# A change to a kernel

A Trainium2 kernel in Tile for eight cores. Each change is traced through the code before it is run; then its result is given, and at the end why.

## The inputs

From the reference program:

~~~python
D_MODEL = 1024
BATCH = 1
SEQ = 512
DEPTH = 1
HEAD_DIM = 64
BRANCH_WIDTH = D_MODEL // 2
N_BRANCH = 3
CONV_WIDTH = BRANCH_WIDTH
CONV_K = 3
FOX_HEADS = BRANCH_WIDTH // HEAD_DIM
SWA_HEADS = BRANCH_WIDTH // HEAD_DIM
SWA_KV_HEADS = 2
SWA_GROUP = SWA_HEADS // SWA_KV_HEADS
WINDOW = 128
BLOCK = 128
N_BUCKETS = 32
MAX_DISTANCE = WINDOW
MEM_LEN = 256
X_HEADS = 4
X_HEAD_DIM = D_MODEL // X_HEADS
_FF_RAW = -(-8 * D_MODEL // 3)
D_FF = -(-_FF_RAW // 256) * 256
IN_COLS = (3 * CONV_WIDTH + 3 * FOX_HEADS * HEAD_DIM + FOX_HEADS
           + (SWA_HEADS + 2 * SWA_KV_HEADS) * HEAD_DIM + N_BRANCH * D_MODEL)
RMS_EPS = 1e-6
NEG_INF = -1e30
kernel_name = "hybrid_conv_fox_swa_block"
_drawn_inputs = setup_float32
def setup_float32(seed: int = 0) -> dict:
    key = jax.random.key(0)
    ks = jax.random.split(key, 22)
    f32 = jnp.float32
    def nrm(k, shape, scale):
        return scale * jax.random.normal(k, shape, f32)
    def gain(k, shape):
        return 1.0 + 0.1 * jax.random.normal(k, shape, f32)
    return {
        "x": nrm(ks[0], (BATCH, SEQ, D_MODEL), 1.0),
        "mem": nrm(ks[1], (BATCH, MEM_LEN, D_MODEL), 1.0),
        "mix_norm_g": gain(ks[2], (DEPTH, D_MODEL)),
        "w_in": nrm(ks[3], (DEPTH, D_MODEL, IN_COLS), D_MODEL ** -0.5),
        "forget_bias": 4.0 + 0.5 * jax.random.normal(ks[4], (DEPTH, FOX_HEADS), f32),
        "conv_w": nrm(ks[5], (DEPTH, CONV_K, CONV_WIDTH), CONV_K ** -0.5),
        "sink": nrm(ks[6], (DEPTH, SWA_HEADS), 0.5),
        "w_branch": nrm(ks[7], (DEPTH, N_BRANCH, BRANCH_WIDTH, D_MODEL), BRANCH_WIDTH ** -0.5),
        "w_mix_out": nrm(ks[8], (DEPTH, D_MODEL, D_MODEL), D_MODEL ** -0.5),
        "rel_bias": nrm(ks[9], (N_BUCKETS, SWA_HEADS), 0.5),
        "xattn_norm_g": gain(ks[10], (DEPTH, D_MODEL)),
        "mem_norm_g": gain(ks[11], (DEPTH, D_MODEL)),
        "w_xq": nrm(ks[12], (DEPTH, D_MODEL, X_HEADS * X_HEAD_DIM), D_MODEL ** -0.5),
        "w_xkv": nrm(ks[13], (DEPTH, D_MODEL, 2 * X_HEADS * X_HEAD_DIM), D_MODEL ** -0.5),
        "w_xo": nrm(ks[14], (DEPTH, X_HEADS * X_HEAD_DIM, D_MODEL), (X_HEADS * X_HEAD_DIM) ** -0.5),
        "ffn_norm_g": gain(ks[15], (DEPTH, D_MODEL)),
        "w_ffn_gate": nrm(ks[16], (DEPTH, D_MODEL, D_FF), D_MODEL ** -0.5),
        "w_ffn_up": nrm(ks[17], (DEPTH, D_MODEL, D_FF), D_MODEL ** -0.5),
        "w_ffn_down": nrm(ks[18], (DEPTH, D_FF, D_MODEL), D_FF ** -0.5),
        "final_norm_g": gain(ks[19], (D_MODEL,)),
    }
def setup_float32(seed=0):
    import zlib
    import numpy as np
    out = dict(_drawn_inputs(seed))
    spreads = {}
    factors = {'sink': 8.0, 'xattn_norm_g': 5.721, 'mem_norm_g': 3.788}
    for name, (base, spread) in spreads.items():
        noise = np.random.default_rng([zlib.crc32(name.encode()), seed]).standard_normal(out[name].shape)
        drawn = base * np.exp(spread * noise) if base else spread * noise
        out[name] = jnp.asarray(drawn.astype(out[name].dtype))
    for name, factor in factors.items():
        out[name] = (out[name] * factor).astype(out[name].dtype)
    return out
def setup_inputs():
    return {k: jnp.asarray(v).astype(jnp.bfloat16) for k, v in setup_float32(0).items()}
~~~

## The kernel

This version passes the check below. Lines that stand in the diff are not repeated here, as marked.

~~~python
import numpy as np
import concourse.bass as bass
from concourse import mybir
BF = mybir.dt.bfloat16
F16 = mybir.dt.float16
F32 = mybir.dt.float32
AF = mybir.ActivationFunctionType
OP = mybir.AluOpType
AX = mybir.AxisListType.X
AXES = ("core_a", "core_b", "hbm")
EPS = 1e-6
NEG = -1e30
def input_shard_spec():
    return {
        "forget_bias": (None, AXES),
        "conv_w": (None, None, AXES),
        "sink": (None, AXES),
        "rel_bias": (None, AXES),
        "w_ffn_gate": (None, None, AXES),
        "w_ffn_up": (None, None, AXES),
    }
def _bucket(n):
    if n < 16:
        return n
    v = np.float32(np.log(np.float32(n) / np.float32(16))) / np.float32(np.log(8.0)) * np.float32(16)
    return min(16 + int(v), 31)
def _constants():
    c = np.zeros((128, 1280), np.float32)
    c[:, 0:128] = np.eye(128)
    q = np.arange(128)[:, None]
    k = np.arange(128)[None, :]
    c[:, 128:256] = np.where(k <= q, 0.0, NEG)
    for u in range(384):
        d = 255 - u
        if 0 <= d < 128:
            c[_bucket(d), 256 + u] = 1.0
        else:
            c[32, 256 + u] = NEG
    c[1, 640] = -1.0
    c[:, 768:896] = (q % 64 == k % 64)
    c[:, 896:1024] = (q <= k)
    c[:, 1024:1152] = 1.0
    return c
def kernel(tc, ins, outs):
    nc = tc.nc
    out = outs[0]
    V, S, G, T = nc.vector, nc.scalar, nc.gpsimd, nc.tensor
    pid = nc.sync.partition_id()
    import ml_dtypes
    consts = nc.inline_tensor(_constants().astype(ml_dtypes.bfloat16), name="kconsts")
    eye32 = nc.inline_tensor(np.eye(128, dtype=np.float32), name="keye32")
    scratch = nc.dram_tensor("toepl", [128 * 384], BF)
    x = ins["x"][0]
    mem = ins["mem"][0]
    w_in = ins["w_in"][0].rearrange("(k p) c -> p k c", p=128)
    wkv_d = ins["w_xkv"][0].rearrange("(k p) c -> p k c", p=128)
    from contextlib import ExitStack
    es = ExitStack()
    with es:
        es.enter_context(nc.allow_non_contiguous_dma(reason="small strided loads"))
        es.enter_context(nc.allow_low_precision(reason="bf16 activations"))
        wp = es.enter_context(tc.sbuf_pool(name="wp", bufs=1))
        ap_ = es.enter_context(tc.sbuf_pool(name="act", bufs=1))
        st1_es = ExitStack()
        st1 = st1_es.enter_context(tc.sbuf_pool(name="st1", bufs=1))
        tmp = st1_es.enter_context(tc.sbuf_pool(name="tmp", bufs=2))
        psp = es.enter_context(tc.psum_pool(name="psp", bufs=1))
        def ps(shape, dt=F32, name="ps", tag="a"):
            return psp.tile(shape, dt, name=name, tag="ps" + tag, bufs=5 if tag == "a" else 3)
        kvrecv = ap_.tile([128, 8, 512], F16, name="kvrecv")
        grecv = ap_.tile([128, 8, 192], BF, name="grecv")
        yrecv = [ap_.tile([128, 10, 64], BF, name="yrecv%d" % b) for b in range(3)]
# ... lines 73 to 91 stand in the diff
        p4 = pid // 4
        ldw(256, 2560 + pid * 64, 64)
        ldw(320, 3720 + p4 * 64, 64)
        ldw(384, 3072 + pid, 1)
        ldw(0, 1536 + pid * 64, 64)
        ldw(64, 3080 + pid * 64, 64)
        ldw(128, 2048 + pid * 64, 64)
        ldw(192, 3592 + p4 * 64, 64)
        ldw(386, pid * 64, 64)
        ldw(450, 512 + pid * 64, 64)
        ldw(514, 1024 + pid * 64, 64)
        for b in range(3):
            ldw(578 + b * 128, 3848 + b * 1024 + pid * 128, 128)
        fb16 = wp.tile([128, 1], BF, name="fb16")
        S.dma_start(fb16[:, :], ins["forget_bias"][0:1, 0:1].to_broadcast([128, 1]))
        sk16 = wp.tile([128, 1], BF, name="sk16")
        S.dma_start(sk16[:], ins["sink"][0:1, 0:1].to_broadcast([128, 1]))
        cw16 = wp.tile([128, 3], BF, name="cw16")
        S.dma_start(cw16[0:64, :], ins["conv_w"][0].rearrange("k c -> c k"))
        zpad = st1.tile([64, 516], F32, name="zpad")
        G.memset(zpad[:, 0:2], 0.0)
        mem_sb = st1.tile([128, 2, 1024], BF, name="mem_sb")
        nc.sync.dma_start(mem_sb[:], mem.rearrange("(t p) c -> p t c", p=128))
        wkv = st1.tile([128, 8, 256], BF, name="wkv")
        nc.sync.dma_start(wkv[:, :, 0:128], wkv_d[:, :, bass.ds(pid * 128, 128)])
        nc.sync.dma_start(wkv[:, :, 128:256], wkv_d[:, :, bass.ds(1024 + pid * 128, 128)])
        x_own = st1.tile([64, 1024], BF, name="x_own")
# ... lines 119 to 143 stand in the diff
            return cc.remote_dma_broadcast_einops(dst_ap, src_ap, remote_sem=sem, repeat="R p f -> S p R f")
        def ysend_to(b, src, sem):
            i1 = a2a(yrecv[b][0:64, 1:9, :], src, sem)
            i2 = a2a(yrecv[b][64:128, 0:8, :], src, sem)
            return i1 + i2
        eps = wp.tile([128, 1], F32, name="eps")
        V.memset(eps[:], EPS)
        one = wp.tile([128, 1], F32, name="one")
        V.memset(one[:], 1.0)
        ones_bf = wp.tile([128, 128], BF, name="ones_bf")
        V.memset(ones_bf[:], 1.0)
        ones_f = wp.tile([128, 128], F32, name="ones_f")
# ... lines 156 to 165 stand in the diff
            for t in range(4):
# ... lines 167 to 195 stand in the diff
            psv.append(pv)
            for t2 in range(2):
                t = h * 2 + t2
# ... lines 199 to 205 stand in the diff
        v_sb = st1.tile([128, 4, 128], BF, name="v_sb")
        for h in range(2):
            V.tensor_mul(fz[:, 2 * h:2 * h + 2], psv[h][:, :, 128], rs_x[:, 2 * h:2 * h + 2])
        fa = tmp.tile([128, 4], F32, name="fa")
        S.activation(fa[:], fz[:], AF.Abs, bias=fb[:])
        S.activation(fa[:], fa[:], AF.Exp, scale=-1.0)
        S.activation(fa[:], fa[:], AF.Ln, bias=one[:])
        V.tensor_scalar(fz[:], fz[:], fb[:], 0.0, OP.add, OP.min)
        nlf = tmp.tile([128, 4], F32, name="nlf")
        V.tensor_sub(nlf[:], fa[:], fz[:])
        lh = wp.tile([128, 2, 4, 2], BF, name="lh")
        V.tensor_copy(lh[:, 0], nlf[:].unsqueeze(2).to_broadcast([128, 4, 2]))
        V.tensor_sub(lh[:, 1], nlf[:].unsqueeze(2).to_broadcast([128, 4, 2]), lh[:, 0])
# ... lines 219 to 272 stand in the diff
            o = sb[:, n % 2, 128:256] if n == 0 else sb[:, n % 2, :]
# ... lines 274 to 284 stand in the diff
            parts = [(0, qi * 128), (qi * 128, n)] if qi else [(0, n)]
            for a, e in parts:
# ... lines 287 to 327 stand in the diff
                n, c = h * 2 + j // 2, j % 2
                if n == 0 and c == 0:
                    continue
# ... lines 331 to 336 stand in the diff
            if n:
                T.matmul(o, lhsT=v_sb[:, n - 1, 64:128], rhs=sT[:, n, 0, :], start=True, stop=False)
# ... lines 339 to 371 stand in the diff
            for k4 in range(4):
                k = h * 4 + k4
                for t in range(2):
                    T.transpose(pm_[:, k4, t * 128:(t + 1) * 128], mem_sb[:, t, k * 128:(k + 1) * 128], ident)
                if k % 2:
# ... lines 377 to 383 stand in the diff
        for t in range(2):
            for k in range(8):
                T.matmul(pkv[:, 256 + t * 128:384 + t * 128], lhsT=mT[:, k, t * 128:(t + 1) * 128],
                         rhs=wkv[:, k, 128:256], start=(k == 0), stop=(k == 7))
        kvsend = st1.tile([128, 512], F16, name="kvsend")
        V.tensor_mul(kvsend[:, 0:256], pkv[:, 0:256], rb_m[:])
        for t in range(2):
            S.activation(kvsend[:, 256 + t * 128:384 + t * 128], pkv[:, 256 + t * 128:384 + t * 128], AF.Copy,
                         scale=rs_m[:, t:t + 1])
        n_kv = a2a(kvrecv[:], kvsend[:], sem_kv, srcS=False)
# ... lines 394 to 400 stand in the diff
        cc.wait_inc(sem_g, n_g, acquire=[grecv[:]])
        cc.wait_inc(sem_y1, n_y1, acquire=[yrecv[1][:]])
        cc.wait_inc(sem_kv, n_kv, acquire=[kvrecv[:]])
        st1_es.close()
        late = es.enter_context(tc.sbuf_pool(name="late", bufs=1, reuse_waits="tile"))
        e32 = late.tile([128, 128], F32, name="e32")
        nc.sync.dma_start(e32[:], eye32[:, :])
        fin_bc = late.tile([128, 512], BF, name="fin_bc")
        for h in range(2):
            nc.sync.dma_start(fin_bc[h * 64:(h + 1) * 64, :],
                              ins["final_norm_g"][h * 512:(h + 1) * 512].unsqueeze(0).to_broadcast([64, 512]))
        wg = late.tile([128, 8, 352], BF, name="wg")
        wu = late.tile([128, 8, 352], BF, name="wu")
        nc.sync.dma_start(wg[:], ins["w_ffn_gate"][0].rearrange("(k p) c -> p k c", p=128))
        nc.sync.dma_start(wu[:], ins["w_ffn_up"][0].rearrange("(k p) c -> p k c", p=128))
        wdd = ins["w_ffn_down"][0].rearrange("(r f) c -> r f c", r=8)
        wd = []
        for r in range(8):
            wdr = late.tile([128, 3, 1024], BF, name="wd%d" % r)
# ... lines 420 to 524 stand in the diff
        for m in range(3):
# ... lines 526 to 535 stand in the diff
            S.activation(s1[0:w, :], t1[0:w, :], AF.Silu)
            t2 = late.tile([128, 512], BF, name="t2", bufs=2)
            V.tensor_mul(t2[0:w, :], put[0:w, :], rall[0:w, :])
            hsend = late.tile([128, 8, 64], BF, name="hsend%d" % m)
            V.tensor_mul(hsend[0:w], s1[0:w, :].rearrange("p (s t) -> p s t", s=8),
                         t2[0:w, :].rearrange("p (s t) -> p s t", s=8))
            n_h.append(a2a(hrecv[m][0:w], hsend[0:w], sem_h[m]))
        S.preload_act_table_set("natural_log_exp_and_others")
# ... lines 544 to 549 stand in the diff
            w = 128 if m < 2 else 96
            for hf in range(2):
# ... lines 552 to 573 stand in the diff
~~~

## The check

Each version is built for the chip and then run in the instruction-level simulator with its race detector on. The run must end, and the outputs must be finite and agree with the reference within bounds. A version can fail by a data race, a semaphore race, a deadlock, NaN or inf, wrong values, a read of memory that it has not written, or a refusal by the build. The simulator fills memory that was never written with NaN and refuses most reads of bytes that still belong to an earlier tile. Tile gives a tile its slot at its first write; tiles of one tag take their slots in the order in which the code first writes them, while other ready work may be reordered; a deadlock over slots is found when the kernel is built.

## Change 1, to the kernel above

~~~diff
--- before.py
+++ after.py
@@ -73,19 +73,25 @@
         xrecv = [ap_.tile([128, 8, 256], BF, name="xrecv%d" % h) for h in range(2)]
         rrecv = ap_.tile([128, 8, 64], F32, name="rrecv")
         hrecv = [ap_.tile([128, 8, 64], BF, name="hrecv%d" % m) for m in range(3)]
-        orecv = ap_.tile([128, 8, 512], BF, name="orecv")
-        S.preload_act_table_set("natural_log_exp_and_others")
+        orecv = [ap_.tile([128, 8, 256], BF, name="orecv%d" % h) for h in range(2)]
+        ET = mybir.EngineType
+        es.enter_context(tc.manual_schedule(engines={ET.PE, ET.Activation, ET.DVE, ET.Pool, ET.SP}))
         x_sb = st1.tile([128, 4, 1024], BF, name="x_sb")
         xv = x.rearrange("(t p) c -> p t c", p=128)
         cst = wp.tile([128, 1280], BF, name="cst")
-        gsb = wp.tile([32, 128], BF, name="gsb")
-        S.dma_start(cst[:], consts[:, :])
+        idt = wp.tile([128, 128], BF, name="idt")
+        gm8 = wp.tile([8, 128], BF, name="gm8")
+        gsb = wp.tile([24, 128], BF, name="gsb")
+        rb16 = wp.tile([128, 1], BF, name="rb16")
+        S.dma_start(idt[:], consts[:, 0:128])
+        S.dma_start(gm8[:], ins["mix_norm_g"][0].rearrange("(k p) -> k p", p=128))
         for c4 in range(4):
             nc.sync.dma_start(x_sb[:, :, c4 * 256:(c4 + 1) * 256], xv[:, :, c4 * 256:(c4 + 1) * 256])
-        for i, nm in enumerate(("mix_norm_g", "mem_norm_g", "xattn_norm_g", "ffn_norm_g")):
+        S.dma_start(rb16[0:32, :], ins["rel_bias"][:, 0:1])
+        S.dma_start(cst[:, 128:1280], consts[:, 128:1280])
+        S.preload_act_table_set("natural_log_exp_and_others")
+        for i, nm in enumerate(("mem_norm_g", "xattn_norm_g", "ffn_norm_g")):
             S.dma_start(gsb[i * 8:(i + 1) * 8, :], ins[nm][0].rearrange("(k p) -> k p", p=128))
-        rb16 = wp.tile([128, 1], BF, name="rb16")
-        S.dma_start(rb16[0:32, :], ins["rel_bias"][:, 0:1])
         w1 = st1.tile([128, 8, 962], BF, name="w1")
         def ldw(dst0, src, n):
             nc.sync.dma_start(w1[:, :, dst0:dst0 + n], w_in[:, :, bass.ds(src, n)])
@@ -119,25 +125,25 @@
         nc.sync.dma_start(x_own[:], x[bass.ds(pid * 64, 64), :])
         wb = wp.tile([128, 3, 4, 1024], BF, name="wb")
         for b in (0, 2, 1):
-            nc.sync.dma_start(wb[:, b], ins["w_branch"][0, b].rearrange("(i p) c -> p i c", p=128))
+            for i in range(4):
+                nc.sync.dma_start(wb[:, b, i], ins["w_branch"][0, b, i * 128:(i + 1) * 128, :])
         def load_sq(nm, pool=wp):
             w = pool.tile([128, 8, 1024], BF, name="sb_" + nm)
-            src = ins[nm][0].rearrange("(k p) c -> p k c", p=128)
-            for h in range(2):
-                nc.sync.dma_start(w[:, h * 4:(h + 1) * 4], src[:, h * 4:(h + 1) * 4])
+            for k in range(8):
+                nc.sync.dma_start(w[:, k], ins[nm][0, k * 128:(k + 1) * 128, :])
             return w
         wmix = load_sq("w_mix_out")
         wxq = load_sq("w_xq")
         wxo = load_sq("w_xo")
-        ident = cst[:, 0:128]
+        ident = idt[:]
         cmask = cst[:, 128:256]
         onehot = cst[0:33, 256:640]
         cc = es.enter_context(tc.collective(
             replica_groups=[list(range(8))],
-            shared_outs=[kvrecv[:], grecv[:], rrecv[:], orecv[:]] + [t[:] for t in yrecv + xrecv + hrecv],
-            sems=12,
+            shared_outs=[kvrecv[:], grecv[:], rrecv[:]] + [t[:] for t in yrecv + xrecv + hrecv + orecv],
+            sems=13,
         ))
-        sem_kv, sem_g, sem_y0, sem_y1, sem_y2, sem_x0, sem_x1, sem_r, sem_h0, sem_h1, sem_h2, sem_o = cc.sems
+        sem_kv, sem_g, sem_y0, sem_y1, sem_y2, sem_x0, sem_x1, sem_r, sem_h0, sem_h1, sem_h2, sem_o0, sem_o1 = cc.sems
         def a2a(dst_ap, src_ap, sem, srcS=True):
             if srcS:
                 return cc.remote_dma_broadcast_einops(dst_ap, src_ap, remote_sem=sem, rearrange="R p S f -> S p R f")
@@ -156,10 +162,10 @@
         V.memset(ones_f[:], 1.0)
         rba = wp.tile([128, 128], BF, name="rba")
         V.memset(rba[32:33, :], 1.0)
-        pgc = ps([128, 32], BF, name="pgc", tag="b")
-        T.transpose(pgc[:], gsb[:], cst[0:32, 0:32])
-        gcol = wp.tile([128, 32], F32, name="gcol")
-        V.tensor_copy(gcol[:], pgc[:])
+        pgm = ps([128, 8], BF, name="pgm", tag="b")
+        T.transpose(pgm[:], gm8[:], idt[0:8, 0:8])
+        gmix = wp.tile([128, 8], F32, name="gmix")
+        V.tensor_copy(gmix[:], pgm[:])
         xT = st1.tile([128, 8, 512], BF, name="xT")
         for k in range(8):
             pt = ps([128, 4, 128], BF, name="pt", tag="ab"[k % 2])
@@ -167,29 +173,39 @@
                 T.transpose(pt[:, t, :], x_sb[:, t, k * 128:(k + 1) * 128], ident)
             o = xT[:, k, :].rearrange("p (t q) -> p t q", t=4)
             if k % 2:
-                S.activation(o, pt[:], AF.Copy, scale=gcol[:, k:k + 1])
+                S.activation(o, pt[:], AF.Copy, scale=gmix[:, k:k + 1])
             else:
-                V.tensor_scalar(o, pt[:], gcol[:, k:k + 1], None, OP.mult)
-        def rstd_rows(src, nt, name):
-            ss = wp.tile([128, nt], F32, name="ss_" + name)
-            for t in range(nt):
-                sq = tmp.tile([128, 1024], BF, name="sq")
-                if t % 2:
-                    S.activation(sq[:], src[:, t, :], AF.Square, accum_out=ss[:, t:t + 1])
-                else:
-                    V.scalar_tensor_tensor(sq[:], src[:, t, :], 1.0, src[:, t, :], OP.mult, OP.mult,
-                                           accum_out=ss[:, t:t + 1])
+                V.tensor_scalar(o, pt[:], gmix[:, k:k + 1], None, OP.mult)
+        pss = st1.tile([128, 4, 256], BF, name="pss")
+        sT = st1.tile([128, 4, 2, 128], BF, name="sT")
+        def sumsq(eng, src, acc):
+            if eng is S:
+                S.activation(sT[:].rearrange("p a b q -> p (a b q)"), src, AF.Square, accum_out=acc)
+            else:
+                V.scalar_tensor_tensor(pss[:].rearrange("p a b -> p (a b)"), src, 1.0, src, OP.mult, OP.mult, accum_out=acc)
+        def rstd_of(ss, nt, name):
             rs = wp.tile([128, nt], F32, name="rs_" + name)
             S.activation(rs[:], ss[:], AF.Ln, scale=1.0 / 1024, bias=eps[:])
             S.activation(rs[:], rs[:], AF.Exp, scale=-0.5)
             dg = st1.tile([128, nt, 128], F32, name="dg_" + name)
             V.tensor_mul(dg[:], ident.unsqueeze(1).to_broadcast([128, nt, 128]),
                          rs[:].unsqueeze(2).to_broadcast([128, nt, 128]))
+            return rs, dg
+        def rstd_row(dg, nt, name):
             pr = ps([128, nt * 128], name="prb", tag="b")
             T.matmul(pr[:], lhsT=ones_f[:], rhs=dg[:].rearrange("p t q -> p (t q)"), start=True, stop=True)
             rb = st1.tile([128, nt * 128], F32, name="rb_" + name)
             S.copy(rb[:], pr[:])
-            return rs, rb
+            return rb
+        V.tensor_copy(rba[0:32, :], rb16[0:32, :].to_broadcast([32, 128]))
+        pw = ps([128, 384], name="pw", tag="b")
+        T.matmul(pw[:], lhsT=rba[0:33, :], rhs=onehot, start=True, stop=True)
+        wext = tmp.tile([128, 384], BF, name="wext")
+        S.copy(wext[:], pw[:])
+        G.dma_start(scratch[:].rearrange("(p f) -> p f", f=384), wext[:])
+        btile = st1.tile([128, 256], BF, name="btile")
+        toe = bass.AP(scratch, 127, [[383, 128], [1, 256]])
+        G.dma_start(btile[:], toe)
         psv = []
         for h in range(2):
             pv = ps([128, 2, 130], name="psv", tag="a")
@@ -199,7 +215,18 @@
                 for k in range(8):
                     T.matmul(pv[:, t2, 0:129], lhsT=xT[:, k, t * 128:(t + 1) * 128], rhs=w1[:, k, 256:385],
                              start=(k == 0), stop=(k == 7))
-        rs_x, rb_x = rstd_rows(x_sb, 4, "x")
+        ss_x = wp.tile([128, 4], F32, name="ss_x")
+        for t in range(4):
+            sumsq(S if t % 2 else V, x_sb[:, t, :], ss_x[:, t:t + 1])
+        rs_x, dg_x = rstd_of(ss_x, 4, "x")
+        def proj(c0, m, name):
+            p = ps([128, 512], name=name, tag="b")
+            for k in range(8):
+                T.matmul(p[0:m, :], lhsT=w1[:, k, c0:c0 + m], rhs=xT[:, k, :], start=(k == 0), stop=(k == 7))
+            return p
+        p1 = proj(0, 128, "p1")
+        p2 = proj(128, 128, "p2")
+        rb_x = rstd_row(dg_x, 4, "x")
         fb = wp.tile([128, 1], F32, name="fb")
         V.tensor_copy(fb[:], fb16[:])
         fz = tmp.tile([128, 4], F32, name="fz")
@@ -219,54 +246,43 @@
         for h in range(2):
             V.tensor_mul(v_sb[:, 2 * h:2 * h + 2, :], psv[h][:, :, 0:128],
                          rs_x[:, 2 * h:2 * h + 2].unsqueeze(2).to_broadcast([128, 2, 128]))
-        def proj(c0, m, name):
-            p = ps([128, 512], name=name, tag="b")
-            for k in range(8):
-                T.matmul(p[0:m, :], lhsT=w1[:, k, c0:c0 + m], rhs=xT[:, k, :], start=(k == 0), stop=(k == 7))
-            return p
+        ngm = wp.tile([2, 1], F32, name="ngm")
+        V.tensor_copy(ngm[:], cst[0:2, 640:641])
+        cw = wp.tile([64, 3], F32, name="cw")
+        V.tensor_copy(cw[:], cw16[0:64, :])
+        skc = wp.tile([128, 1], F32, name="skc")
+        V.tensor_copy(skc[:], sk16[:])
         qall = st1.tile([128, 512], BF, name="qall")
         kall = st1.tile([128, 512], BF, name="kall")
-        p1 = proj(0, 128, "p1")
         V.scalar_tensor_tensor(qall[:], p1[:], 0.125, rb_x[:], OP.mult, OP.mult)
-        p2 = proj(128, 128, "p2")
         V.tensor_mul(kall[:], p2[:], rb_x[:])
-        V.tensor_copy(rba[0:32, :], rb16[0:32, :].to_broadcast([32, 128]))
-        pw = ps([128, 384], name="pw", tag="a")
-        T.matmul(pw[:], lhsT=rba[0:33, :], rhs=onehot, start=True, stop=True)
-        wext = tmp.tile([128, 384], BF, name="wext")
-        V.tensor_copy(wext[:], pw[:])
-        S.dma_start(scratch[:].rearrange("(p f) -> p f", f=384), wext[:])
-        btile = st1.tile([128, 256], BF, name="btile")
-        toe = bass.AP(scratch, 127, [[383, 128], [1, 256]])
-        S.dma_start(btile[:], toe)
-        skc = wp.tile([128, 1], F32, name="skc")
-        V.tensor_copy(skc[:], sk16[:])
-        psc = ps([2, 512], name="psc", tag="b")
+        rb2 = st1.tile([64, 512], F32, name="rb2")
+        S.activation(rb2[:], rb_x[0:64, :], AF.Square)
+        psc = ps([2, 512], name="psc", tag="a")
         for j in range(4):
             for i in range(j + 1):
                 for l in range(2):
                     T.matmul(psc[:, j * 128:(j + 1) * 128], lhsT=lh[:, l, i, :],
                              rhs=cst[:, 896:1024] if i == j else cst[:, 1024:1152],
                              start=(i == 0 and l == 0), stop=(i == j and l == 1))
-        ngm = wp.tile([2, 1], F32, name="ngm")
-        V.tensor_copy(ngm[:], cst[0:2, 640:641])
+        p3 = proj(386, 128, "p3")
+        p4_ = proj(514, 64, "p4")
         fh = st1.tile([2, 512], BF, name="fh")
         V.tensor_copy(fh[:], psc[:])
         kg = st1.tile([2, 512], BF, name="kg")
         V.scalar_tensor_tensor(kg[:], fh[:], ngm[:], psc[:], OP.mult, OP.add)
-        rb2 = st1.tile([64, 512], F32, name="rb2")
-        S.activation(rb2[:], rb_x[0:64, :], AF.Square)
-        p3 = proj(386, 128, "p3")
         c_sb = st1.tile([64, 512], F32, name="c_sb")
         S.copy(c_sb[:], p3[64:128, :])
         b_sb = st1.tile([64, 512], F32, name="b_sb")
         V.tensor_mul(b_sb[:], p3[0:64, :], rb_x[0:64, :])
-        p4_ = proj(514, 64, "p4")
         V.tensor_mul(rb2[:], rb2[:], p4_[0:64, :])
         V.tensor_mul(zpad[:, 2:514], rb2[:], c_sb[:])
-        cw = wp.tile([64, 3], F32, name="cw")
-        V.tensor_copy(cw[:], cw16[0:64, :])
+        ss_m = wp.tile([128, 2], F32, name="ss_m")
+        for t in range(2):
+            sumsq(S, mem_sb[:, t, :], ss_m[:, t:t + 1])
+        rs_m, dg_m = rstd_of(ss_m, 2, "m")
         sn = []
+        mx = tmp.tile([128, 4], F32, name="mx")
         for n in range(4):
             if n % 2 == 0:
                 sb = ps([128, 2, 256], name="s_s")
@@ -274,11 +290,21 @@
             ks = kall[64:128, 0:128] if n == 0 else kall[64:128, (n - 1) * 128:(n + 1) * 128]
             T.matmul(o, lhsT=qall[64:128, n * 128:(n + 1) * 128], rhs=ks, start=True, stop=False)
             T.matmul(o, lhsT=ident, rhs=btile[:, 128:256] if n == 0 else btile[:], start=False, stop=True)
+            V.tensor_reduce(mx[:, n:n + 1], o, AX, OP.max)
             sn.append(o)
+        nm4 = tmp.tile([128, 4], F32, name="nm4")
+        V.tensor_scalar(nm4[:], mx[:], skc[:], -1.0, OP.max, OP.mult)
+        rs4 = tmp.tile([128, 4], F32, name="rs4")
+        es4 = tmp.tile([128, 4], F32, name="es4")
+        S.activation(es4[:], nm4[:], AF.Exp, bias=skc[:])
+        for n in range(4):
+            o = pss[:, n, 128:256] if n == 0 else pss[:, n, :]
+            S.activation(o, sn[n], AF.Exp, bias=nm4[:, n:n + 1], accum_out=rs4[:, n:n + 1])
         s01 = ps([128, 512], name="s_f01")
         s2 = ps([128, 512], name="s_f2")
         s3 = ps([128, 512], name="s_f3")
         sf = [s01[:, 0:128], s01[:, 128:384], s2[:, 0:384], s3[:, 0:512]]
+        prs, rsf = [], []
         for qi in range(4):
             n = (qi + 1) * 128
             s = sf[qi]
@@ -287,41 +313,38 @@
                 T.matmul(s[:, a:e], lhsT=qall[0:64, qi * 128:n], rhs=kall[0:64, a:e], start=True, stop=False)
                 T.matmul(s[:, a:e], lhsT=ones_bf[0:2, :], rhs=kg[:, a:e], start=False, stop=(e != n))
             T.matmul(s[:, qi * 128:n], lhsT=ident, rhs=cmask, start=False, stop=True)
-        cy = st1.tile([64, 512], F32, name="cy")
-        V.tensor_scalar(cy[:], zpad[:, 0:512], cw[:, 0:1], None, OP.mult)
-        V.scalar_tensor_tensor(cy[:], zpad[:, 1:513], cw[:, 1:2], cy[:], OP.mult, OP.add)
-        V.scalar_tensor_tensor(cy[:], zpad[:, 2:514], cw[:, 2:3], cy[:], OP.mult, OP.add)
-        yc = st1.tile([64, 8, 64], BF, name="yc")
-        V.tensor_mul(yc[:], cy[:].rearrange("p (s t) -> p s t", s=8), b_sb[:].rearrange("p (s t) -> p s t", s=8))
-        n_y0 = ysend_to(0, yc[:], sem_y0)
-        mx = tmp.tile([128, 4], F32, name="mx")
-        for n in range(4):
-            V.tensor_reduce(mx[:, n:n + 1], sn[n], AX, OP.max)
-        nm4 = tmp.tile([128, 4], F32, name="nm4")
-        V.tensor_scalar(nm4[:], mx[:], skc[:], -1.0, OP.max, OP.mult)
-        rs4 = tmp.tile([128, 4], F32, name="rs4")
-        es4 = tmp.tile([128, 4], F32, name="es4")
-        S.activation(es4[:], nm4[:], AF.Exp, bias=skc[:])
-        pss = st1.tile([128, 4, 256], BF, name="pss")
-        for n in range(4):
-            o = pss[:, n, 128:256] if n == 0 else pss[:, n, :]
-            S.activation(o, sn[n], AF.Exp, bias=nm4[:, n:n + 1], accum_out=rs4[:, n:n + 1])
+        for qi in range(4):
+            n = (qi + 1) * 128
+            s = sf[qi]
+            nm = tmp.tile([128, 1], F32, name="nm", bufs=4)
+            V.tensor_reduce(nm[:], s, AX, OP.max, negate=True)
+            pr = tmp.tile([128, 512], BF, name="pr", bufs=4)
+            rs = tmp.tile([128, 1], F32, name="rsf", bufs=4)
+            S.activation(pr[:, 0:n], s, AF.Exp, bias=nm[:], accum_out=rs[:])
+            prs.append(pr)
+            rsf.append(rs)
+        gsend = st1.tile([128, 8, 3, 64], BF, name="gsend")
+        def gate_mm(b):
+            return proj(578 + b * 128, 128, "pg")
+        ges = {}
+        def gate_mul(b, pg):
+            ge = tmp.tile([128, 512], F32, name="ge")
+            V.tensor_mul(ge[:], pg[:], rb_x[:])
+            ges[b] = ge
+        def gate_act(b):
+            ge = ges[b]
+            S.activation(ge[:], ge[:], AF.Exp, scale=-1.0)
+            S.activation(ge[:], ge[:], AF.Ln, bias=one[:])
+            S.activation(gsend[:, :, b, :], ge[:].rearrange("p (s t) -> p s t", s=8), AF.Exp, scale=-1.0)
+        pg0 = gate_mm(0)
+        pg1 = gate_mm(1)
         V.tensor_add(rs4[:], rs4[:], es4[:])
         rr4 = tmp.tile([128, 4], F32, name="rr4")
         V.reciprocal(rr4[:], rs4[:])
-        gsend = st1.tile([128, 8, 3, 64], BF, name="gsend")
-        def gate(b):
-            pg = proj(578 + b * 128, 128, "pg")
-            ge = tmp.tile([128, 512], F32, name="ge")
-            V.tensor_mul(ge[:], pg[:], rb_x[:])
-            S.activation(ge[:], ge[:], AF.Exp, scale=-1.0)
-            S.activation(ge[:], ge[:], AF.Ln, bias=one[:])
-            S.activation(gsend[:, :, b, :], ge[:].rearrange("p (s t) -> p s t", s=8), AF.Exp, scale=-1.0)
-        gate(0)
         for n in range(4):
             o = pss[:, n, 128:256] if n == 0 else pss[:, n, :]
             V.tensor_scalar(o, o, rr4[:, n:n + 1], None, OP.mult)
-        sT = st1.tile([128, 4, 2, 128], BF, name="sT")
+        gate_mul(0, pg0)
         for h in range(2):
             pT = ps([128, 4, 128], BF, name="pTs")
             for j in range(4):
@@ -331,6 +354,22 @@
                 T.transpose(pT[:, j, :], pss[:, n, c * 128:(c + 1) * 128], ident)
             a = 1 if h == 0 else 0
             S.copy(sT[:, 2 * h:2 * h + 2].rearrange("p a b q -> p (a b) q")[:, a:4, :], pT[:, a:4, :])
+        gate_act(0)
+        prTs = []
+        def fox_T(qi):
+            n = (qi + 1) * 128
+            pr = prs[qi]
+            rr = tmp.tile([128, 1], F32, name="rrf", bufs=4)
+            V.reciprocal(rr[:], rsf[qi][:])
+            V.tensor_scalar(pr[:, 0:n], pr[:, 0:n], rr[:], None, OP.mult)
+            pT = ps([128, 4, 128], BF, name="pT")
+            for kb in range(qi + 1):
+                T.transpose(pT[:, kb, :], pr[:, kb * 128:(kb + 1) * 128], ident)
+            prT = tmp.tile([128, 4, 128], BF, name="prT", bufs=4)
+            V.tensor_copy(prT[:, 0:qi + 1, :], pT[:, 0:qi + 1, :])
+            prTs.append(prT)
+        fox_T(0)
+        fox_T(1)
         ysw = ps([128, 512], name="ysw")
         for n in range(4):
             o = ysw[0:64, n * 128:(n + 1) * 128]
@@ -339,33 +378,35 @@
             T.matmul(o, lhsT=v_sb[:, n, 64:128], rhs=sT[:, n, 1, :], start=(n == 0), stop=True)
         ys = st1.tile([64, 8, 64], BF, name="ys")
         S.copy(ys[:], ysw[0:64, :].rearrange("p (s t) -> p s t", s=8))
-        n_y2 = ysend_to(2, ys[:], sem_y2)
-        gate(1)
+        fox_T(2)
+        fox_T(3)
+        gate_mul(1, pg1)
+        gate_act(1)
+        pg2 = gate_mm(2)
         yf = ps([64, 512], name="yf")
         for qi in range(4):
             n = (qi + 1) * 128
-            s = sf[qi]
-            nm = tmp.tile([128, 1], F32, name="nm")
-            V.tensor_reduce(nm[:], s, AX, OP.max, negate=True)
-            pr = tmp.tile([128, 512], BF, name="pr")
-            rs = tmp.tile([128, 1], F32, name="rsf")
-            S.activation(pr[:, 0:n], s, AF.Exp, bias=nm[:], accum_out=rs[:])
-            rr = tmp.tile([128, 1], F32, name="rrf")
-            V.reciprocal(rr[:], rs[:])
-            V.tensor_scalar(pr[:, 0:n], pr[:, 0:n], rr[:], None, OP.mult)
-            pT = ps([128, 4, 128], BF, name="pT")
             for kb in range(qi + 1):
-                T.transpose(pT[:, kb, :], pr[:, kb * 128:(kb + 1) * 128], ident)
-            prT = tmp.tile([128, 4, 128], BF, name="prT")
-            V.tensor_copy(prT[:, 0:qi + 1, :], pT[:, 0:qi + 1, :])
-            for kb in range(qi + 1):
-                T.matmul(yf[:, qi * 128:n], lhsT=v_sb[:, kb, 0:64], rhs=prT[:, kb, :], start=(kb == 0), stop=(kb == qi))
-            if qi == 1:
-                gate(2)
+                T.matmul(yf[:, qi * 128:n], lhsT=v_sb[:, kb, 0:64], rhs=prTs[qi][:, kb, :],
+                         start=(kb == 0), stop=(kb == qi))
         yfo = st1.tile([64, 8, 64], BF, name="yfo")
         V.tensor_copy(yfo[:], yf[:].rearrange("p (s t) -> p s t", s=8))
+        gate_mul(2, pg2)
+        gate_act(2)
+        cy = st1.tile([64, 512], F32, name="cy")
+        V.tensor_scalar(cy[:], zpad[:, 0:512], cw[:, 0:1], None, OP.mult)
+        V.scalar_tensor_tensor(cy[:], zpad[:, 1:513], cw[:, 1:2], cy[:], OP.mult, OP.add)
+        V.scalar_tensor_tensor(cy[:], zpad[:, 2:514], cw[:, 2:3], cy[:], OP.mult, OP.add)
+        yc = st1.tile([64, 8, 64], BF, name="yc")
+        V.tensor_mul(yc[:], cy[:].rearrange("p (s t) -> p s t", s=8), b_sb[:].rearrange("p (s t) -> p s t", s=8))
+        n_y2 = ysend_to(2, ys[:], sem_y2)
+        n_y1 = ysend_to(1, yfo[:], sem_y1)
+        n_y0 = ysend_to(0, yc[:], sem_y0)
         n_g = a2a(grecv[:], gsend[:].rearrange("p s b t -> p s (b t)"), sem_g)
-        n_y1 = ysend_to(1, yfo[:], sem_y1)
+        pgc = ps([128, 24], BF, name="pgc", tag="b")
+        T.transpose(pgc[:], gsb[:], idt[0:24, 0:24])
+        gcol = wp.tile([128, 32], F32, name="gcol")
+        V.tensor_copy(gcol[:, 8:32], pgc[:])
         mT = st1.tile([128, 8, 256], BF, name="mT")
         for h in range(2):
             pm_ = ps([128, 4, 256], BF, name="ptm", tag="b")
@@ -377,7 +418,7 @@
                     S.activation(mT[:, k, :], pm_[:, k4, :], AF.Copy, scale=gcol[:, 8 + k:9 + k])
                 else:
                     V.tensor_scalar(mT[:, k, :], pm_[:, k4, :], gcol[:, 8 + k:9 + k], None, OP.mult)
-        rs_m, rb_m = rstd_rows(mem_sb, 2, "m")
+        rb_m = rstd_row(dg_m, 2, "m")
         pkv = ps([128, 512], name="pkv", tag="b")
         for k in range(8):
             T.matmul(pkv[:, 0:256], lhsT=wkv[:, k, 0:128], rhs=mT[:, k, :], start=(k == 0), stop=(k == 7))
@@ -394,7 +435,7 @@
         xoT = ap_.tile([128, 512], BF, name="xoT")
         pxo = ps([128, 8, 64], BF, name="pxo", tag="b")
         for k in range(8):
-            T.transpose(pxo[:, k, :], x_own[:, k * 128:(k + 1) * 128], cst[0:64, 0:64])
+            T.transpose(pxo[:, k, :], x_own[:, k * 128:(k + 1) * 128], idt[0:64, 0:64])
         V.tensor_copy(xoT[:].rearrange("p (k t) -> p k t", k=8), pxo[:])
         cc.wait_inc(sem_y0, n_y0, acquire=[yrecv[0][:]])
         cc.wait_inc(sem_y2, n_y2, acquire=[yrecv[2][:]])
@@ -420,105 +461,123 @@
             wd.append(wdr)
             nc.sync.dma_start(wdr[:, 0:2, :], wdd[r, 0:256, :].rearrange("(m p) c -> p m c", p=128))
             nc.sync.dma_start(wdr[0:96, 2, :], wdd[r, 256:352, :])
-        macc = late.tile([128, 8, 64], F32, name="macc")
-        mpr = late.tile([128, 8, 64], F32, name="mpr")
-        mg = late.tile([128, 8, 64], BF, name="mg")
-        for n, b in enumerate((0, 2, 1)):
-            pb = ps([128, 8, 64], name="pb")
-            for m in range(8):
-                for i in range(4):
-                    T.matmul(pb[:, m, :], lhsT=wb[:, b, i, m * 128:(m + 1) * 128],
-                             rhs=yrecv[b][:, 2 * i + 1, :],
-                             start=(i == 0), stop=(i == 3))
-            V.tensor_mul((macc if n == 0 else mpr)[:], pb[:], grecv[:, :, b * 64:(b + 1) * 64])
-            if n:
-                V.tensor_add((macc if n == 1 else mg)[:], macc[:], mpr[:])
-        def mm64(w, rhs, name):
-            p = ps([128, 8, 64], name=name)
-            for m in range(8):
-                for k in range(8):
-                    T.matmul(p[:, m, :], lhsT=w[:, k, m * 128:(m + 1) * 128], rhs=rhs[:, k, :],
-                             start=(k == 0), stop=(k == 7))
+        ident16 = late.tile([128, 128], F16, name="ident16")
+        G.tensor_copy(ident16[:], ident)
+        pair = late.tile([128, 128], F32, name="pair")
+        G.tensor_copy(pair[:], cst[:, 768:896])
+        HS = (slice(0, 4), slice(4, 8))
+        def T8(nm, dt):
+            return late.tile([128, 8, 64], dt, name=nm)
+        macc, mpr, mg = T8("macc", F32), T8("mpr", F32), T8("mg", BF)
+        for n, b in enumerate((2, 0, 1)):
+            for h in range(2):
+                pb = ps([128, 4, 64], name="pb")
+                for m in range(4):
+                    for i in range(4):
+                        T.matmul(pb[:, m, :], lhsT=wb[:, b, i, (h * 4 + m) * 128:(h * 4 + m + 1) * 128],
+                                 rhs=yrecv[b][:, 2 * i + 1, :], start=(i == 0), stop=(i == 3))
+                hs = HS[h]
+                V.tensor_mul((macc if n == 0 else mpr)[:, hs], pb[:], grecv[:, hs, b * 64:(b + 1) * 64])
+                if n:
+                    V.tensor_add((macc if n == 1 else mg)[:, hs], macc[:, hs], mpr[:, hs])
+        def mm64(w, rhs, name, tag="a", mid=None):
+            p = [ps([128, 4, 64], name=name, tag=tag) for _ in range(2)]
+            for ph in range(2):
+                for m in range(8):
+                    for k in range(ph * 4, ph * 4 + 4):
+                        T.matmul(p[m // 4][:, m % 4, :], lhsT=w[:, k, m * 128:(m + 1) * 128], rhs=rhs[:, k, :],
+                                 start=(k == 0), stop=(k == 7))
+                if ph == 0 and mid is not None:
+                    mid()
             return p
-        def rstd_T(xs, name):
-            sq = late.tile([128, 8, 64], BF, name="sqT")
-            S.activation(sq[:], xs[:], AF.Square)
-            p = ps([128, 64], name="pss")
+        def gain(c, h):
+            return gcol[:, c + h * 4:c + h * 4 + 4].unsqueeze(2).to_broadcast([128, 4, 64])
+        def rstd_sum(sq):
+            p = ps([128, 64], name="pss", tag="b")
             for k in range(8):
                 T.matmul(p[:], lhsT=ones_bf[:], rhs=sq[:, k, :], start=(k == 0), stop=(k == 7))
+            return p
+        def rstd_fin(p, name):
             l = late.tile([128, 64], F32, name="lnT")
             S.activation(l[:], p[:], AF.Ln, scale=1.0 / 1024, bias=eps[:])
             r = late.tile([128, 64], F32, name=name)
             S.activation(r[:], l[:], AF.Exp, scale=-0.5)
             return r
         pm = mm64(wmix, mg, "pm")
-        x2 = late.tile([128, 8, 64], F32, name="x2")
-        V.tensor_add(x2[:], pm[:], xoT[:].rearrange("p (k t) -> p k t", k=8))
-        xq_in = late.tile([128, 8, 64], BF, name="xq_in")
-        V.tensor_mul(xq_in[:], x2[:], gcol[:, 16:24].unsqueeze(2).to_broadcast([128, 8, 64]))
-        r2 = rstd_T(x2, "r2")
-        pq = mm64(wxq, xq_in, "pq")
-        qT = late.tile([128, 8, 64], F16, name="qT")
-        V.scalar_tensor_tensor(qT[:], pq[:], 0.0625, r2[:].unsqueeze(1).to_broadcast([128, 8, 64]), OP.mult, OP.mult)
-        psx = ps([128, 2, 256], name="psx")
+        x2, xq_in, sq2 = T8("x2", F32), T8("xq_in", BF), T8("sqT2", BF)
+        xov = xoT[:].rearrange("p (k t) -> p k t", k=8)
+        for h in range(2):
+            V.tensor_add(x2[:, HS[h]], pm[h][:], xov[:, HS[h]])
+            V.tensor_mul(xq_in[:, HS[h]], x2[:, HS[h]], gain(16, h))
+            S.activation(sq2[:, HS[h]], x2[:, HS[h]], AF.Square)
+        box = []
+        pq = mm64(wxq, xq_in, "pq", mid=lambda: box.append(rstd_sum(sq2)))
+        r2 = rstd_fin(box[0], "r2")
+        qT = T8("qT", F16)
+        for h in range(2):
+            V.scalar_tensor_tensor(qT[:, HS[h]], pq[h][:], 0.0625, r2[:].unsqueeze(1).to_broadcast([128, 4, 64]),
+                                   OP.mult, OP.mult)
+        psx = []
         for pr_ in range(2):
+            p = ps([128, 256], name="psx", tag="b")
+            psx.append(p)
             for k in range(2):
                 for hh in range(2):
                     r = 2 * (2 * pr_ + hh) + k
-                    T.matmul(psx[hh * 64:(hh + 1) * 64, pr_, :], lhsT=qT[:, r, :], rhs=kvrecv[:, r, 0:256],
+                    T.matmul(p[hh * 64:(hh + 1) * 64, :], lhsT=qT[:, r, :], rhs=kvrecv[:, r, 0:256],
                              start=(k == 0), stop=(k == 1))
         nmx = late.tile([128, 2], F32, name="nmx")
-        V.tensor_reduce(nmx[:], psx[:], AX, OP.max, negate=True)
-        ident16 = late.tile([128, 128], F16, name="ident16")
-        G.tensor_copy(ident16[:], ident)
         px = late.tile([128, 2, 256], F16, name="px")
         rsx = late.tile([128, 2], F32, name="rsx")
+        rrx = late.tile([128, 2], F32, name="rrx")
+        pxT = late.tile([128, 2, 2, 128], F16, name="pxT")
+        oT = T8("oT", BF)
         for pr_ in range(2):
-            S.activation(px[:, pr_, :], psx[:, pr_, :], AF.Exp, bias=nmx[:, pr_:pr_ + 1], accum_out=rsx[:, pr_:pr_ + 1])
-        rrx = late.tile([128, 2], F32, name="rrx")
-        V.reciprocal(rrx[:], rsx[:])
-        ppx = ps([128, 2, 2, 128], F16, name="ppx")
+            c = slice(pr_, pr_ + 1)
+            V.tensor_reduce(nmx[:, c], psx[pr_][:], AX, OP.max, negate=True)
+            S.activation(px[:, pr_, :], psx[pr_][:], AF.Exp, bias=nmx[:, c], accum_out=rsx[:, c])
         for pr_ in range(2):
-            V.tensor_scalar(px[:, pr_, :], px[:, pr_, :], rrx[:, pr_:pr_ + 1], None, OP.mult)
+            c = slice(pr_, pr_ + 1)
+            V.reciprocal(rrx[:, c], rsx[:, c])
+            V.tensor_scalar(px[:, pr_, :], px[:, pr_, :], rrx[:, c], None, OP.mult)
+            pp_ = ps([128, 2, 128], F16, name="ppx", tag="a")
             for mh in range(2):
-                T.transpose(ppx[:, pr_, mh, :], px[:, pr_, mh * 128:(mh + 1) * 128], ident16[:])
-        pxT = late.tile([128, 2, 2, 128], F16, name="pxT")
-        V.tensor_copy(pxT[:], ppx[:])
-        po = ps([128, 8, 64], name="po")
-        for r in range(8):
-            h = r // 2
-            for mh in range(2):
-                T.matmul(po[:, r, :], lhsT=kvrecv[:, r, 256 + mh * 128:384 + mh * 128],
-                         rhs=pxT[:, h // 2, mh, (h % 2) * 64:(h % 2 + 1) * 64], start=(mh == 0), stop=(mh == 1))
-        oT = late.tile([128, 8, 64], BF, name="oT")
-        V.tensor_copy(oT[:], po[:])
-        x3 = late.tile([128, 8, 64], F32, name="x3")
+                T.transpose(pp_[:, mh, :], px[:, pr_, mh * 128:(mh + 1) * 128], ident16[:])
+            if pr_:
+                V.tensor_copy(pxT[:, pr_], pp_[:])
+            else:
+                S.copy(pxT[:, pr_], pp_[:])
+        for pr_ in range(2):
+            po = ps([128, 4, 64], name="po", tag="b")
+            for r4 in range(4):
+                r = pr_ * 4 + r4
+                h = r // 2
+                for mh in range(2):
+                    T.matmul(po[:, r4, :], lhsT=kvrecv[:, r, 256 + mh * 128:384 + mh * 128],
+                             rhs=pxT[:, pr_, mh, (h % 2) * 64:(h % 2 + 1) * 64], start=(mh == 0), stop=(mh == 1))
+            if pr_:
+                V.tensor_copy(oT[:, HS[pr_]], po[:])
+            else:
+                S.copy(oT[:, HS[pr_]], po[:])
+        px3 = mm64(wxo, oT, "px3")
+        x3, sq3 = T8("x3", F32), T8("sqT3", BF)
         n_x = []
         for h, sem in enumerate((sem_x0, sem_x1)):
-            px3 = ps([128, 4, 64], name="px3")
-            for m in range(4):
-                for k in range(8):
-                    T.matmul(px3[:, m, :], lhsT=wxo[:, k, (h * 4 + m) * 128:(h * 4 + m + 1) * 128], rhs=oT[:, k, :],
-                             start=(k == 0), stop=(k == 7))
-            hs = slice(h * 4, h * 4 + 4)
-            V.tensor_add(x3[:, hs], px3[:], x2[:, hs])
+            hs = HS[h]
+            V.tensor_add(x3[:, hs], px3[h][:], x2[:, hs])
             xsend = late.tile([128, 4, 64], BF, name="xsend%d" % h)
-            V.tensor_mul(xsend[:], x3[:, hs], gcol[:, 24 + h * 4:28 + h * 4].unsqueeze(2).to_broadcast([128, 4, 64]))
+            V.tensor_mul(xsend[:], x3[:, hs], gain(24, h))
             n_x.append(a2a(xrecv[h][:], xsend[:].rearrange("p k t -> p (k t)"), sem, srcS=False))
-        r3 = rstd_T(x3, "r3")
+            S.activation(sq3[:, hs], x3[:, hs], AF.Square)
+        r3 = rstd_fin(rstd_sum(sq3), "r3")
         n_r = a2a(rrecv[:], r3[:], sem_r, srcS=False)
         S.preload_act_table_set("silu_and_others")
         cc.wait_inc(sem_x0, n_x[0], acquire=[xrecv[0][:]])
         cc.wait_inc(sem_x1, n_x[1], acquire=[xrecv[1][:]])
         cc.wait_inc(sem_r, n_r, acquire=[rrecv[:]])
-        pxt = ps([128, 4, 128], name="pxt")
         x3v = x3[:].rearrange("p (h j) t -> p j h t", h=2)
         x3j = late.tile([128, 4, 2, 64], F32, name="x3j")
         G.tensor_copy(x3j[:], x3v)
-        for j in range(4):
-            T.transpose(pxt[:, j, :], x3j[:, j].rearrange("p h t -> p (h t)"), e32[:])
-        x3t = late.tile([128, 512], F32, name="x3t")
-        V.tensor_copy(x3t[:], pxt[:].rearrange("p j d -> p (j d)"))
         rall = rrecv[:].rearrange("p r t -> p (r t)")
         sem_h = (sem_h0, sem_h1, sem_h2)
         n_h = []
@@ -526,10 +585,12 @@
             w = 128 if m < 2 else 96
             pgt = ps([128, 512], name="pgt")
             put = ps([128, 512], name="put")
-            for wt, p in ((wg, pgt), (wu, put)):
-                for k in range(8):
-                    T.matmul(p[0:w, :], lhsT=wt[:, k, m * 128:m * 128 + w], rhs=xrecv[k // 4][:, :, (k % 4) * 64:(k % 4 + 1) * 64],
-                             start=(k == 0), stop=(k == 7))
+            for ph in ((0, 4), (4, 8)) if m == 0 else ((0, 8),):
+                for wt, p in ((wg, pgt), (wu, put)):
+                    for k in range(*ph):
+                        T.matmul(p[0:w, :], lhsT=wt[:, k, m * 128:m * 128 + w],
+                                 rhs=xrecv[k // 4][:, :, (k % 4) * 64:(k % 4 + 1) * 64],
+                                 start=(k == 0), stop=(k == 7))
             t1 = late.tile([128, 512], F32, name="t1", bufs=2)
             V.tensor_mul(t1[0:w, :], pgt[0:w, :], rall[0:w, :])
             s1 = late.tile([128, 512], BF, name="s1", bufs=2)
@@ -544,6 +605,11 @@
         for m in range(3):
             w = 128 if m < 2 else 96
             cc.wait_inc(sem_h[m], n_h[m], acquire=[hrecv[m][:]])
+        pxt = ps([128, 4, 128], name="pxt", tag="b")
+        for j in range(4):
+            T.transpose(pxt[:, j, :], x3j[:, j].rearrange("p h t -> p (h t)"), e32[:])
+        x3t = late.tile([128, 512], F32, name="x3t")
+        V.tensor_copy(x3t[:], pxt[:].rearrange("p j d -> p (j d)"))
         pd_ = ps([128, 512], name="pdn")
         for i in range(24):
             m, r = divmod(i, 8)
@@ -552,22 +618,25 @@
                 T.matmul(pd_[hf * 64:(hf + 1) * 64, :], lhsT=hrecv[m][0:w, r, :],
                          rhs=wd[r][0:w, m, hf * 512:(hf + 1) * 512], start=(i == 0), stop=(i == 23))
         osend = late.tile([128, 512], BF, name="osend")
-        x4 = x3t
-        V.tensor_add(x4[:], pd_[:], x3t[:])
-        sq4 = osend
-        ss4 = late.tile([128, 1], F32, name="ss4")
-        S.activation(sq4[:], x4[:], AF.Square, accum_out=ss4[:])
-        pair = late.tile([128, 128], F32, name="pair")
-        G.tensor_copy(pair[:], cst[:, 768:896])
-        pp = ps([128, 1], name="pp")
-        T.matmul(pp[:], lhsT=pair[:], rhs=ss4[:], start=True, stop=True)
+        ss4 = late.tile([128, 2], F32, name="ss4")
+        pp = ps([128, 1], name="pp", tag="b")
+        for h in range(2):
+            hc = slice(h * 256, h * 256 + 256)
+            V.tensor_add(x3t[:, hc], pd_[:, hc], x3t[:, hc])
+            S.activation(osend[:, hc], x3t[:, hc], AF.Square, accum_out=ss4[:, h:h + 1])
+            T.matmul(pp[:], lhsT=pair[:], rhs=ss4[:, h:h + 1], start=(h == 0), stop=(h == 1))
         l4 = late.tile([128, 1], F32, name="l4")
         S.activation(l4[:], pp[:], AF.Ln, scale=1.0 / 1024, bias=eps[:])
         r4 = late.tile([128, 1], F32, name="r4")
         S.activation(r4[:], l4[:], AF.Exp, scale=-0.5)
-        V.scalar_tensor_tensor(osend[:], x4[:], r4[:], fin_bc[:], OP.mult, OP.mult)
-        n_o = a2a(orecv[:], osend[:], sem_o, srcS=False)
-        cc.wait_inc(sem_o, n_o, acquire=[orecv[:]])
+        n_o = []
+        for h in range(2):
+            hc = slice(h * 256, h * 256 + 256)
+            V.scalar_tensor_tensor(osend[:, hc], x3t[:, hc], r4[:], fin_bc[:, hc], OP.mult, OP.mult)
+            n_o.append(a2a(orecv[h][:], osend[:, hc], (sem_o0, sem_o1)[h], srcS=False))
         od = out[0].rearrange("(r t) c -> t r c", r=8)
-        nc.sync.dma_start(od[:, :, 0:512], orecv[0:64])
-        S.dma_start(od[:, :, 512:1024], orecv[64:128])
+        for h in range(2):
+            cc.wait_inc((sem_o0, sem_o1)[h], n_o[h], acquire=[orecv[h][:]])
+            for hf in range(2):
+                (nc.sync if hf == 0 else S).dma_start(od[:, :, hf * 512 + h * 256:hf * 512 + (h + 1) * 256],
+                                                      orecv[h][hf * 64:(hf + 1) * 64])
~~~

### Trace

1. Hunks in order.
 - Loads: `orecv` splits in two; `manual_schedule` over five engines; `idt`, `gm8`, a 24-row `gsb`; `cst` loaded from column 128.
 - Weights: `wb` and the square weights load in row pieces. Semaphores go from 12 to 13.
 - Gains: `pgm`/`gmix` replace the early `pgc`. `rstd_rows` splits into `sumsq`, `rstd_of`, `rstd_row`; `pss` and `sT` become scratch.
 - Bias: `pw`, `wext`, `btile` move up, DMAs go to `G`.
 - Attention: `p1`..`p4_`, softmaxes, gates and `fox_T` are reordered; `pr`, `nm`, `rsf`, `rrf`, `prT` get 4 buffers. Sends move to the end.
 - Late: `pb` in halves; `mm64` returns two tiles and runs k in two phases; `psx`, `ppx`, `po` per half; `sqT2`, `sqT3`.
 - FFN and end: phases for m == 0, `pxt` moved, final norm and output in halves.

2. Does anything read the unwritten `cst[:, 0:128]`? Former readers now use `idt`: `ident = idt[:]`, `idt[0:24, 0:24]`, `idt[0:64, 0:64]`, `idt[0:8, 0:8]`. The remaining reads are columns 128:256, 256:640, 640, 768:896, 896:1152, all covered by `S.dma_start(cst[:, 128:1280], consts[:, 128:1280])`.

3. Gains: `gsb` rows 0-7 are mem, 8-15 xattn, 16-23 ffn. `V.tensor_copy(gcol[:, 8:32], pgc[:])` puts them at 8, 16 and 24. Readers use `8 + k`, `gain(16, h)`, `gain(24, h)`. Columns 0:8 of `gcol` have no reader, since `gmix` took over mix.

4. Scratch: `sumsq` on `S` writes all 4*2*128 = 1024 columns of `sT`; on `V` all 4*256 = 1024 of `pss`. The softmax writes to `pss` and the later `S.copy(sT...)` follow in program order, and Tile tracks the overlaps. For n = 0 the loops use only `pss[:, 0, 128:256]`, and the c == 0 transpose is skipped.

5. Can the "b" tag (3 slots) deadlock in order? The sequence is `pgm`, four `pt`, `pw`, `p1`, `p2`, `prb`, `p3`, `p4_`, pg0, pg1, pg2, `pgc`, `ptm`. `prb` needs the slot of `pw`, freed by `S.copy(wext[:], pw[:])`, earlier on ScalarE. `p3` takes the slot of `prb` (copied), `p4_` that of `p1`, freed by the `qall` op; that op waits on `rb_x`, which comes from `prb`, already issued. pg0 takes that of `p2` (the `kall` op), pg1 that of `p3` (`c_sb`, `b_sb`), pg2 that of `p4_` (the `rb2` multiply). No release waits on a later TensorE instruction.

6. The "a" tag (5 slots): four `pt`, two `psv`, `psc`, two `sb`, `s01`, `s2`, `s3`, two `pTs`, fox 0 and 1, `ysw`, fox 2 and 3, `yf`. `s01` takes the slot of `psv[0]`, freed by `v_sb`. `s3` takes that of `psc`, freed by `kg`. `pTs` takes `sb`, freed by the `pss` Exps. fox_T(0) takes `s01`, whose Exps for qi 0 and 1 are issued before. `ysw` takes `s3`, freed by the Exp of qi = 3. `yf` takes fox 0, freed by its `prT` copy. Order holds throughout.

7. The DRAM hop: `G.dma_start(scratch...)`, then `G.dma_start(btile[:], toe)`. Queue order would not make this safe, but Tile generates the semaphores from its tracked dependencies. The change alters the issuing queue, not the data dependence.

8. `mm64` allocates two tiles `[128, 4, 64]` fp32, 1024 bytes per partition each, one bank apiece. So `p[0]` holds m = 0..3 at columns 0, 64, 128, 192 of one bank. The loops are `for ph in range(2): for m in range(8): for k in range(ph * 4, ph * 4 + 4)` with `start=(k == 0), stop=(k == 7)`. Are several groups open in one bank at once? Phase 0 runs m = 0 with k 0..3 and leaves it open, then opens m = 1 with start, then m = 2, then m = 3.

9. By the Trainium skill's PSUM page, a start matmul clears the written bits over the whole 2 KiB bank for the quadrants it writes, not only its own columns. Data stays.
 - m = 0, k = 0: bank bits cleared, columns 0:64 set; k 1..3 add.
 - m = 1, k = 0: the bank's bits are cleared again, columns 0:64 included; 64:128 set.
 - m = 2 and m = 3 repeat this. After phase 0 only columns 192:256 have bits set.
 - Phase 1, m = 0, k = 4, start False: bits clear, so the matmul overwrites the k 0..3 sum and sets the bits; k 5..7 add.
 - m = 1 and m = 2 the same. m = 3 accumulates correctly.
 - `p[1]` behaves alike: m = 4, 5, 6 lose their first half, m = 7 is right.

10. Could something separate or restore these groups? Output partitions are all 128, so all groups share every quadrant. No memset or single-start scheme is printed. The `mid()` matmuls go to a separate "b" tile. The old loop finished k 0..7 for each m before the next start, so its clears were harmless. Nothing closes this suspicion.

11. Size: `mm64` serves `pm`, `pq` and `px3`. In each, six of eight output blocks keep only the contraction over k = 4..7, 512 of 1024 terms. `x2`, the queries and `x3` are finite but heavily off, and `x2` and `x3` carry straight into the output. All columns are written, so no NaN arises, and no error is raised.

12. Other interleavings. FFN phases at m == 0 alternate `pgt` and `put`, two tiles in two banks with one group each: sound. `psx` interleaves hh = 0 and 1 on partitions 0-63 and 64-127, different quadrants: sound. `po` completes mh 0, 1 per r4 before the next start. `pp` is one group with a start at h = 0.

13. Output: `orecv[h][hf * 64:...]` is `[64, 8, 256]` against `od` columns hf*512 + h*256, width 256: matching. Thirteen names unpack thirteen semaphores. Space: `pr` and `prT` add 4 KiB, the removed `sq` returns 4 KiB; other growth is small.

14. Weighing: slot order, gains and sends hold on the printed lines. The `mm64` phase split loses half sums on every schedule, since TensorE runs matmuls in program order. The forecast is finite output with wrong values.

Verdict before the run: it gives wrong values (chance of passing: 4 in 100).

### Result

The version was refused by the build.

~~~text
ValueError: Not enough space for pool "late" with 95.1875 kb per partition, max_allocated=0 in MemoryType.SB. There was 94.21875 kb per partition left
Pool allocated at kernel.py:513
~~~

## Trying a fix

The message says that pool "late" needs 95.1875 kb per partition and 94.21875 kb is left: 992 bytes short. The printed "late" tiles add up to exactly 97472 bytes. Previously `rstd_T` named both squares "sqT", one slot of 1024 bytes; `T8("sqT2", BF)` and `T8("sqT3", BF)` now take two, and the second name sets off the overflow. A repair has to free 992 bytes. Sharing one name frees 1024, and the first squares are dead once `rstd_sum(sq2)` has read them. Hidden behind this is the fault of step 9: `mm64` opens four groups in one bank, each start clearing the others' bits. Each bank can be given a single start covering all its columns; row 0 of `cst` columns 640:768 is zero and supplies a harmless one.

~~~diff
--- before.py
+++ after.py
@@ -483,9 +483,12 @@
         def mm64(w, rhs, name, tag="a", mid=None):
             p = [ps([128, 4, 64], name=name, tag=tag) for _ in range(2)]
+            for q in p:
+                T.matmul(q[:].rearrange("p a b -> p (a b)"), lhsT=cst[0:1, 640:768], rhs=cst[0:1, 896:1152],
+                         start=True, stop=False)
             for ph in range(2):
                 for m in range(8):
                     for k in range(ph * 4, ph * 4 + 4):
                         T.matmul(p[m // 4][:, m % 4, :], lhsT=w[:, k, m * 128:(m + 1) * 128], rhs=rhs[:, k, :],
-                                 start=(k == 0), stop=(k == 7))
+                                 start=False, stop=(k == 7))
                 if ph == 0 and mid is not None:
                     mid()
@@ -561,5 +564,5 @@
                 S.copy(oT[:, HS[pr_]], po[:])
         px3 = mm64(wxo, oT, "px3")
-        x3, sq3 = T8("x3", F32), T8("sqT3", BF)
+        x3, sq3 = T8("x3", F32), T8("sqT2", BF)
         n_x = []
         for h, sem in enumerate((sem_x0, sem_x1)):
~~~

The pool falls to 96448 bytes against 96480 available, so it fits with 32 to spare. The shared slot is rewritten only after matmuls that stand much earlier. In `mm64` the zero product sets every column's bit once per bank, so both phases add onto zero. Risks are the thin space margin, a check on groups opened wide and closed in parts, and a hidden fault in the large reordering. Both known faults are closed, so passing is likelier than not. Chance of passing: 77 in 100.

The patched version stopped with an error in the simulator.

~~~text
concourse.bass_interp.WorkerFailure: Worker process crashed during simulation: 1 (exit code 1), 2 (exit code 1), 3 (exit code 1), 4 (exit code 1), 5 (exit code 1), 6 (exit code 1), 7 (exit code 1), 8 (exit code 1)
Worker 1 raised RuntimeError: I-916: start=False matmul into pm_876 outside an open accumulation group in that PSUM bank (none started, already stopped, or the data belongs to another group): missing start=True?
(The other workers' errors are in this exception's `raised`, and on stderr.)
~~~

### A second try, on top of the first

The first fault is gone: the pool "late" now fits and the simulator ran. The cure for the hidden fault of step 9 fell short. The message names `pm_876`, the first result of `mm64`, and a start=False matmul outside an open group in its bank. The opener started one group over 256 columns; m = 0 stopped at k = 7, and m = 1, k = 4 then likely found the bank's group already stopped. Separate starts would instead lose half sums. So each bank must hold one group at a time, each finished before the next starts. Only m = 0 and m = 4, which lie in different banks, can be left open across the phases; the other six blocks run k = 0..7 whole in phase 1. The `m == 0` FFN phases have this shape already.

~~~diff
--- before.py
+++ after.py
@@ -483,12 +483,9 @@
         def mm64(w, rhs, name, tag="a", mid=None):
             p = [ps([128, 4, 64], name=name, tag=tag) for _ in range(2)]
-            for q in p:
-                T.matmul(q[:].rearrange("p a b -> p (a b)"), lhsT=cst[0:1, 640:768], rhs=cst[0:1, 896:1152],
-                         start=True, stop=False)
             for ph in range(2):
-                for m in range(8):
-                    for k in range(ph * 4, ph * 4 + 4):
+                for m in range(8) if ph else (0, 4):
+                    for k in range(0 if m % 4 else ph * 4, ph * 4 + 4):
                         T.matmul(p[m // 4][:, m % 4, :], lhsT=w[:, k, m * 128:(m + 1) * 128], rhs=rhs[:, k, :],
-                                 start=False, stop=(k == 7))
+                                 start=(k == 0), stop=(k == 7))
                 if ph == 0 and mid is not None:
                     mid()
~~~

Every block now starts at k = 0 and stops at k = 7, and no other group starts in its bank between. m = 0 and m = 4 take k 0..3 in phase 0 and 4..7 in phase 1, the rest take all eight, so no term is lost or doubled. `mid()` writes its own bank. Slots and space are unchanged. What remains is a fault elsewhere in the reordering that the crash hid. Chance of passing: 87 in 100.

The patched version passed the check.

The run confirms that `late` fits and that one open group per bank in `mm64` passes; the patched version was not run on a chip. It cures both faults. Six of eight blocks lose the phase split. The second cause's "each bank must hold one group at a time" is too strong: `psx` holds two, in different quadrants. "Only m = 0 and m = 4" is too strong as well: with a start at k = 0 of every block, any one block per bank could be left open, provided that no other block of its bank starts before it stops. The first patch's single start was sound by the chip's written bits, since a stop clears none of them; what refused it was the simulator's rule on open groups.

## Why change 1 failed

The builder's capacity check decides: `late` must fit beside `wp` and `ap_`, since `st1_es.close()` has released `st1` and `tmp`. The earlier kernel had 576 bytes spare. The second square tile adds 1,024, and `wp` grows by another 544: `idt` (256), `gm8` (256) and `gmix` (32), while `cst` keeps its 1,280 columns. The growth of `wp` alone would have fitted; the second square alone would not.

The second rule is for PSUM. By the Trainium skill's PSUM page, a start clears the written bits of the whole bank in the quadrants written. The simulator, as the second run shows, also refuses a start=False matmul outside an open group in its bank. The kernel before the change met both, because its `mm64` ran k = 0..7 of a block before the next start.

On a chip. The build refuses this version, so no program exists and nothing reaches a chip.

The trace in hindsight. Step 13 went wrong: "`pr` and `prT` add 4 KiB, the removed `sq` returns 4 KiB; other growth is small". The first two figures are right, but they concern `tmp`, which is closed before `late` exists. The other growth is not small enough: 544 bytes in `wp` and 1,024 in `late` come to 1,568, against 576 spare. The pools that coexist at the end were never summed.

The printed shapes were enough. `late` gives 97,472 bytes, `ap_` 37,632 and `wp` about 78,720, with tiny tiles rounded up to 32 bytes. The total is 213,824 against 212,992 for the 208 KiB usable by the Trainium skill's SBUF page, over by 832. That differs by 160 bytes from the message's shortage but points the same way.

Steps 8 to 11 describe a second fault in `mm64`. It was never run as the change wrote it: the build stopped first, and both patches altered the loop. Step 11's "no error is raised" holds for the chip's rule. The second run shows that the simulator guards open groups as well, so wrong values were not the only failure to forecast. Step 14 ranked this fault first although a refusal by the build comes earlier.

To carry over. When a change splits a reused tile into two names or adds tiles to a pool that stays open, add up in bytes the pools that are alive together when each pool is allocated, and leave out of the balance any savings in a pool already closed. When it splits an accumulation into phases, also check which groups are open in each PSUM bank and quadrant at every start and stop.
